# A change to a kernel

A Trainium2 kernel in Tile. Each change is traced through the code before it is run; then its result is given, and at the end why.

## The inputs

From the reference program:

~~~python
D_MODEL = 1024
BATCH = 1
SEQ = 1024
DEPTH = 1
SSM_HEADS = 16
SSM_HEAD_DIM = 64
SSM_WIDTH = SSM_HEADS * SSM_HEAD_DIM
SSM_GROUPS = 2
SSM_STATE = 128
CONV_WIDTH = 4
CHUNK = 128
CONV_DIM = SSM_WIDTH + 2 * SSM_GROUPS * SSM_STATE
ATT_HEADS = 16
ATT_HEAD_DIM = 64
ATT_WIDTH = ATT_HEADS * ATT_HEAD_DIM
Q_BLOCK = 128
MIX_WIDTH = SSM_WIDTH + ATT_WIDTH
D_FF = 4 * D_MODEL
SPLITS = [SSM_WIDTH,
          SSM_WIDTH + CONV_DIM,
          SSM_WIDTH + CONV_DIM + SSM_HEADS,
          SSM_WIDTH + CONV_DIM + SSM_HEADS + ATT_WIDTH,
          SSM_WIDTH + CONV_DIM + SSM_HEADS + 2 * ATT_WIDTH,
          SSM_WIDTH + CONV_DIM + SSM_HEADS + 3 * ATT_WIDTH]
IN_COLS = SPLITS[-1] + ATT_HEADS
DEEPNORM_ALPHA = (2.0 * DEPTH) ** 0.25
DEEPNORM_BETA = (8.0 * DEPTH) ** -0.25
LN_EPS = 1e-5
RMS_EPS = 1e-5
kernel_name = "hymba_ssd_fox_deepnorm_adaln"
_drawn_inputs = setup_inputs
def setup_inputs(seed: int = 0) -> dict:
    key = jax.random.key(seed)
    ks = jax.random.split(key, 24)
    f32 = jnp.float32
    nrm = lambda k, shape, s: jax.random.normal(k, shape, f32) * s
    dt0 = jnp.exp(jax.random.uniform(ks[6], (DEPTH, SSM_HEADS), f32,
                                     np.log(1e-3).astype(np.float32), np.log(1e-1).astype(np.float32)))
    return {
        "x": nrm(ks[0], (BATCH, SEQ, D_MODEL), 1.0),
        "c": nrm(ks[1], (BATCH, D_MODEL), 1.0),
        "w_ada": nrm(ks[2], (DEPTH, D_MODEL, 6 * D_MODEL), 0.5 * D_MODEL ** -0.5),
        "b_ada": nrm(ks[3], (DEPTH, 6 * D_MODEL), 0.01),
        "w_in": nrm(ks[4], (DEPTH, D_MODEL, IN_COLS), D_MODEL ** -0.5),
        "conv_w": nrm(ks[5], (DEPTH, CONV_WIDTH, CONV_DIM), CONV_WIDTH ** -0.5),
        "conv_b": nrm(ks[7], (DEPTH, CONV_DIM), 0.01),
        "dt_bias": dt0 + jnp.log(-jnp.expm1(-dt0)),
        "a_log": jnp.log(jax.random.uniform(ks[8], (DEPTH, SSM_HEADS), f32, 1.0, 16.0)),
        "d_skip": 1.0 + nrm(ks[9], (DEPTH, SSM_HEADS), 0.1),
        "ssm_norm_w": 1.0 + nrm(ks[10], (DEPTH, SSM_WIDTH), 0.05),
        "f_bias": jax.random.uniform(ks[11], (DEPTH, ATT_HEADS), f32, 1.0, 4.0),
        "attn_norm_w": 1.0 + nrm(ks[12], (DEPTH, ATT_WIDTH), 0.05),
        "w_out": nrm(ks[13], (DEPTH, MIX_WIDTH, D_MODEL), DEEPNORM_BETA * MIX_WIDTH ** -0.5),
        "ln1_g": 1.0 + nrm(ks[14], (DEPTH, D_MODEL), 0.05),
        "ln1_b": nrm(ks[15], (DEPTH, D_MODEL), 0.01),
        "w_ff_in": nrm(ks[16], (DEPTH, D_MODEL, D_FF), D_MODEL ** -0.5),
        "w_ff_out": nrm(ks[17], (DEPTH, D_FF, D_MODEL), DEEPNORM_BETA * D_FF ** -0.5),
        "ln2_g": 1.0 + nrm(ks[18], (DEPTH, D_MODEL), 0.05),
        "ln2_b": nrm(ks[19], (DEPTH, D_MODEL), 0.01),
    }
def setup_inputs(seed=0):
    import zlib
    import numpy as np
    out = dict(_drawn_inputs(seed))
    spreads = {}
    factors = {'b_ada': 3.593,
     'conv_b': 8.0,
     'ssm_norm_w': 3.402,
     'attn_norm_w': 3.369,
     'ln1_b': 5.587,
     'ln2_b': 5.694}
    for name, (base, spread) in spreads.items():
        noise = np.random.default_rng([zlib.crc32(name.encode()), seed]).standard_normal(out[name].shape)
        drawn = base * np.exp(spread * noise) if base else spread * noise
        out[name] = __import__('jax').numpy.asarray(drawn.astype(out[name].dtype))
    for name, factor in factors.items():
        out[name] = (out[name] * factor).astype(out[name].dtype)
    return out
~~~

## The kernel

This version passes the check below. Parts that the changes do not touch are left out, as marked.

~~~python
from contextlib import ExitStack, contextmanager
import concourse.bass as bass
import concourse.tile as tile
from concourse import mybir
from concourse.masks import make_identity
from concourse._compat import with_exitstack
F32 = mybir.dt.float32
F32R = mybir.dt.float32r
BF16 = mybir.dt.bfloat16
AF = mybir.ActivationFunctionType
ALU = mybir.AluOpType
PSUM = bass.MemoryType.PSUM
DRAM = bass.MemoryType.DRAM
P = 128
D = 1024
T = 1024
KT = D // P
TB = T // P
NH = 16
NPAIR = 8
NF = 32
ALPHA = 2.0 ** 0.25
LN_EPS = 1e-5
RMS_EPS = 1e-5
NEG = -1.0e30
TAPS = None
@with_exitstack
def layer_kernel(ctx, tc, x, xT, cols, rows3, w_ada, b_ada, w_in, w_dtf, w_out, ln_rows, w1, w2, out):
    nc = tc.nc
    def tap(name, t):
        if TAPS is not None and name in TAPS:
            shape = list(t.shape)
            o = nc.dram_tensor(f"tap_{name}", shape, F32, kind="ExternalOutput").ap()
            nc.sync.dma_start(out=o, in_=t)
    cst = ctx.enter_context(tc.tile_pool(name="cst", bufs=1))
    sb = ctx.enter_context(tc.tile_pool(name="sb", bufs=1))
    sm = ctx.enter_context(tc.tile_pool(name="sm", bufs=4))
    ps = ctx.enter_context(tc.tile_pool(name="ps", bufs=1, space=PSUM))
    dr = ctx.enter_context(tc.tile_pool(name="dr", bufs=1, space=DRAM))
    SLOTS = {"hx": 8, "qk": 8, "v": 4, "w": 3, "raw": 2, "P": 5, "pt": 4, "cum": 2, "misc": 3, "ex": 2}
    def T4(tag, name, dt=F32, shape=(P, 1024)):
        return sb.tile(list(shape), dt, name=name, tag=tag, bufs=SLOTS[tag])
    def R4(tag, name, shape=(P, 1024)):
        return T4(tag, name, F32R, shape)
    PB = {"mm": 1, "S": 2, "t": 2, "o": 1}
    def PT(tag, name, shape=(P, 512), dt=F32):
        return ps.tile(list(shape), dt, name=name, tag=tag, bufs=PB[tag])
    def mm(o, l, r, start, stop):
        nc.tensor.matmul(o, l, r, start=start, stop=stop)
    def load(o, i):
        return nc.sync.dma_start(out=o, in_=i)
    store = load
    @contextmanager
    def after(ins):
        with tc.issue_after(ins.ins):
            yield
    def split(raw, hi, lo, hi_eng="pool", scale=None, lo_eng="dve"):
# ... lines 58 to 69 left out
    identf = cst.tile([P, P], F32, name="identf")
    make_identity(nc, identf)
    identb = cst.tile([P, P], BF16, name="identb")
    nc.vector.tensor_copy(identb, identf)
    ones = cst.tile([P, P], F32, name="ones")
    nc.vector.memset(ones, 1.0)
    tri = cst.tile([P, P], F32, name="tri")
    nc.gpsimd.affine_select(tri, ones, pattern=[[1, P]], compare_op=ALU.is_ge, fill=0.0, base=0,
                            channel_multiplier=-1)
    maskf = cst.tile([P, P], F32, name="maskf")
# ... lines 80 to 82 left out
    maskb = cst.tile([P, P], BF16, name="maskb")
    nc.vector.tensor_copy(maskb, maskf)
    mhalf = cst.tile([P, 8], F32, name="mhalf")
    nc.vector.memset(mhalf, -0.5)
    sgn = cst.tile([P, 32], F32, name="sgn")
    nc.vector.memset(sgn[:, :16], 1.0)
    nc.vector.memset(sgn[:, 16:], -1.0)
    col = cst.tile([P, 156], F32, name="col")
# ... lines 91 to 97 left out
    c_act = cst.tile([P, KT], F32, name="c_act")
    nc.scalar.activation(c_act, col[:, 0:8], AF.Silu)
    SH1, SC1, G1, SH2, SC2, G2 = range(6)
    mod_t = cst.tile([P, 6, KT], F32, name="mod_t")
    def ada_sum(sec, j, tag, name):
        raw = T4(tag, "raw_ada", shape=(P, KT, P))
        load(raw, w_ada[sec * 8 + j])
        nc.gpsimd.tensor_tensor(raw, raw, c_act.unsqueeze(2).broadcast_to([P, KT, P]), op=ALU.mult)
        red = sb.tile([P, P], F32, name="ada_red", tag="q2", bufs=4)
        nc.vector.tensor_reduce(red, raw.rearrange("p k c -> p c k"), axis=mybir.AxisListType.X, op=ALU.add)
        return red
    hT = []
    marks = {}
    ADA_TAGS = ["P"] * 5 + ["pt"] * 4 + ["cum"] * 2 + ["P"] * 5
    HI_DVE = 5
    PE_ADA = 2
    def h_tile(j):
# ... lines 115 to 129 left out
        t = sb.tile([P, 2, T], F32R, name="h_hl", tag="hx", bufs=SLOTS["hx"])
        split(xt, t[:, 0, :], t[:, 1, :], "dve" if j >= HI_DVE else "act")
        hT.append((t[:, 0, :], t[:, 1, :]))
    g_rows = {}
    gsum = {}
    def ada_rest(sec, j):
# ... lines 136 to 138 left out
        if sec in (G1, G2):
            mm(pst, ones, red, True, True)
            if j == 0:
                gsum[sec] = dr.tile([P, 1024], F32, name=f"grow{sec}")
            g = sb.tile([P, P], F32, name="ada_g", tag="q2", bufs=4)
# ... lines 144 to 150 left out
    def ada_some(n):
        for g in pend:
            next(g, None)
        pend.clear()
        for _ in range(min(n, len(rest))):
            g = ada_rest(*rest.pop(0))
            next(g)
            pend.append(g)
    def w_prep(src, hi_eng="pool", tag="w"):
        raw = T4("raw", "raw_w", shape=(P, KT, P))
        ld = load(raw, src)
        w = []
        for kh in range(2):
            t = R4(tag, "w_hl", (P, 2, 4, P))
            split(raw[:, kh * 4:kh * 4 + 4, :], t[:, 0], t[:, 1], hi_eng)
            w.append(t)
        return w, ld
    def wk_(w, k):
        return w[k // 4][:, 0, k % 4, :], w[k // 4][:, 1, k % 4, :]
    def proj(w, half, M=P, o=None, tag="mm", ks=range(KT)):
        if o is None:
            o = PT(tag, "mm_ps")
        ts = slice(half * 512, half * 512 + 512)
        for k in ks:
            whi, wlo = wk_(w, k)
            mm(o[:M], whi, hT[k][0][:, ts], k == 0, False)
            mm(o[:M], whi, hT[k][1][:, ts], False, False)
            mm(o[:M], wlo, hT[k][0][:, ts], False, k == KT - 1)
        return o
    h_tile(0)
    dtf_w = T4("misc", "dtf_w", shape=(P, KT, 32))
    load(dtf_w, w_dtf)
    dtf_t = R4("misc", "dtf_hl", (P, 2, KT, 32))
    split(dtf_w, dtf_t[:, 0], dtf_t[:, 1], "dve")
    ZI, XI, QI, KI, VI = 0, 8, 20, 28, 36
# ... lines 186 to 188 left out
    row3 = cst.tile([P, 48], F32, name="row3")
    load(row3, rows3.partition_broadcast(P))
    dtfb = row3[:, 0:32]
    alog = row3[:, 32:48]
    dtf_raw = T4("misc", "dtf_raw")
    for half in range(2):
        o = proj([dtf_t[:, :, 0:4, :], dtf_t[:, :, 4:8, :]], half, 32, tag=("mm", "o")[half])
# ... lines 196 to 199 left out
    dtn = cst.tile([P, 8, 32], F32, name="dtn")
    nc.vector.tensor_tensor(dtn, tp, dtfb.unsqueeze(1).broadcast_to([P, 8, 32]), op=ALU.add)
    nc.vector.tensor_tensor(dtn, dtn, sgn.unsqueeze(1).broadcast_to([P, 8, 32]), op=ALU.mult)
    wk = T4("misc", "wk", shape=(P, 4, 256))
    u, s_, s2, q_ = (wk[:, i, :] for i in range(4))
    av = dtn.rearrange("p a b -> p (a b)")
# ... lines 206 to 217 left out
    an = cst.tile([P, 16], F32, name="an")
    nc.scalar.activation(an, alog, AF.Exp)
    al = T4("misc", "al", shape=(P, 8, 32))
    nc.vector.tensor_scalar(an, an, -1.0, None, op0=ALU.mult)
    nc.vector.tensor_tensor(al[:, :, :16], dtn[:, :, :16], an.unsqueeze(1).broadcast_to([P, 8, 16]), op=ALU.mult)
# ... lines 223 to 227 left out
    cs = cst.tile([P, 8, 32], F32, name="cs")
    tot = cst.tile([P, 8, 32], F32, name="tot")
    nc.vector.tensor_copy(tot, ttp)
    nc.vector.tensor_copy(cs, csp)
    dte = cst.tile([P, 8, 16], F32, name="dte")
    nc.vector.tensor_tensor(dte, tot[:, :, :16], cs[:, :, :16], op=ALU.subtract)
    nc.scalar.activation(dte, dte, AF.Exp)
    etot = cst.tile([P, 8, 16], F32, name="etot")
    nc.scalar.activation(etot, tot[:, :, :16], AF.Exp)
    rowd = dr.tile([32, T], F32, name="rowd")
    def row_form(first):
        rows = T4("misc", "rows")
        for hb in range(2):
            rp = PT("t", "r_ps")
            for b in range(4):
                nc.tensor.transpose(rp[:16, b * P:(b + 1) * P], cs[:, hb * 4 + b, first:first + 16], identf)
            nc.vector.tensor_copy(rows[:16, hb * 512:hb * 512 + 512], rp[:16])
        load(rowd[first:first + 16, :], rows[:16])
    row_form(0)
    def forget_rows():
        off = cst.tile([P, 8, 16], F32, name="off")
        nc.vector.tensor_copy(off[:, 0, :], tot[:, 0, 16:])
        for b in range(1, 7):
            nc.vector.tensor_tensor(off[:, b, :], off[:, b - 1, :], tot[:, b, 16:], op=ALU.add)
        nc.vector.tensor_tensor(cs[:, 1:, 16:], cs[:, 1:, 16:], off[:, 0:7, :], op=ALU.add)
        row_form(16)
# ... lines 254 to 273 left out
    def z_tile(i):
        w, _ = w_prep(w_in[ZI + i])
        z = T4("qk", "z_s")
        for half in range(2):
            o = proj(w, half, tag="t")
            nc.scalar.activation(z[:, half * 512:half * 512 + 512], o, AF.Silu)
        return z
    persist = ["P", "P", "P", "P", "P", "pt"]
    CT, BN, CBM = [], [], []
    def group_prep(g):
# ... lines 284 to 295 left out
        nc.vector.tensor_tensor(cbm, cbp, tri.unsqueeze(1).broadcast_to([P, 8, P]), op=ALU.mult)
        CT.append(cT)
        BN.append(bn)
        CBM.append(cbm)
    yd = dr.tile([16, P, T], F32, name="yd")
    def ssd(p, xs, z):
# ... lines 302 to 316 left out
        for b in range(7):
            for h in range(2):
                hs = slice(h * 64, h * 64 + 64)
                nc.vector.scalar_tensor_tensor(pv[:, b + 1, hs], pv[:, b, hs], etot[:, b, h0 + h:h0 + h + 1],
                                               stp[:, b, hs], op0=ALU.mult, op1=ALU.add)
        ea = T4("misc", "ea")
        for h in range(2):
            load(ea[h * 64:h * 64 + 64, :], rowd[h0 + h:h0 + h + 1, :].broadcast_to([64, T]))
# ... lines 325 to 346 left out
    FR_AT = 0
# ... lines 348 to 351 left out
    for p in range(NPAIR - 1):
        wn = w_prep(w_in[XI + p + 1])[0]
        ssd(p, *xz[p])
        xz.append((conv_tile(p + 1, "qk", "qk", wn), z_tile(p + 1)))
        if p == FR_AT:
            forget_rows()
# ... lines 358 to 360 left out
    def qkv(p, st):
        ws = [w_prep(w_in[QI + p])]
        yield
        for n, idx, scale in (("q", KI + p, 0.125), ("k", VI + p, 1.0), ("v", None, None)):
            w, _ = ws[-1]
            if idx is not None:
                ws.append(w_prep(w_in[idx]))
                marks["w"] = ws[-1][1]
                st[n] = ts = [R4("qk", f"{n}_st") for _ in range(2)]
            else:
                vT = T4("misc", "vT")
                st["v"] = []
            for half in range(2):
# ... lines 374 to 378 left out
                if idx is not None:
                    e = sm.tile([P, 512], F32, name="qk_e", tag="o_half", bufs=2)
# ... lines 381 to 390 left out
        for half in range(2):
# ... lines 392 to 397 left out
            nc.vector.tensor_tensor(vt[:, :, :, 64:128], o, vt[:, :, :, 0:64].bitcast(F32), op=ALU.subtract)
            st["v"].append(vt)
            yield
    def probs(st, h, g, cum):
        q1, k = st["q"][h], st["k"][h]
        q2 = st["q2"].pop((h, g))
        out = []
        for i in range(2):
            tb = 2 * g + i
            W = (tb + 1) * P
# ... lines 408 to 423 left out
            m = sm.tile([P, 4], F32, name="m", tag="m", bufs=6)
# ... lines 425 to 429 left out
            nc.gpsimd.tensor_scalar(pt, pt, m[:, 3:4], 1.0, op0=ALU.mult, op1=ALU.mult)
            out.append(pt)
        return out
    def swap(st, h, g):
        q1 = st["q"][h]
        t0 = 2 * g * P
        q2 = sb.tile([P, 256], F32R, name="q2", tag="q2", bufs=4)
        store(q2[0:64, :].bitcast(F32), q1[64:128, t0:t0 + 256].bitcast(F32))
        store(q2[64:128, :].bitcast(F32), q1[0:64, t0:t0 + 256].bitcast(F32))
        st.setdefault("q2", {})[h, g] = q2
# ... lines 440 to 459 left out
    def finish(p, g, o, yT):
        gs = slice(g * 256, g * 256 + 256)
        for h in range(2):
            mine = slice(h * 64, h * 64 + 64)
            other = slice(64 - h * 64, 128 - h * 64)
            ot = sm.tile([P, 256], F32, name="o_half", tag="o_2", bufs=2)
# ... lines 466 to 473 left out
    def mod_row(sec, tag, name):
        g = T4(tag, name)
        bb = T4("v", "b_row")
        load(g, gsum[sec])
        load(bb, b_ada[sec * 1024:(sec + 1) * 1024].unsqueeze(0).broadcast_to([P, 1024]))
        nc.vector.scalar_tensor_tensor(g, g, 1.0, bb, op0=ALU.add, op1=ALU.add)
        return g
    def row(i, tag, name):
        r = T4(tag, name) if tag != "hx" else sb.tile([P, 1024], F32, name=name, tag="hx", bufs=SLOTS["hx"])
        load(r, ln_rows[i:i + 1, :].broadcast_to([P, 1024]))
        return r
    def wout_prep(k, tag):
        raw = T4("raw", "raw_o")
        load(raw, w_out[k * P:(k + 1) * P, :])
        if tag == "hx":
            t = sb.tile([P, 2, 1024], F32R, name="wo_hl", tag="hx", bufs=SLOTS["hx"])
# ... lines 490 to 499 left out
    def y_block(part, tb, rtag):
        raw = T4(rtag, "y_raw", shape=(P, KT, P))
# ... lines 502 to 504 left out
        for kh in range(2):
            t = R4("w" if "last" not in marks or (part, tb, kh) == (1, 0, 1) else "P", "y_hl", (P, 2, 4, P))
            split(raw[:, kh * 4:kh * 4 + 4, :], t[:, 0], t[:, 1], "act", lo_eng="pool" if part else "dve")
            parts.append(t)
        nc.scalar.activation(raw, raw, AF.Square)
        red = sb.tile([P, P], F32, name="sq_red", tag="q2", bufs=4)
        nc.vector.tensor_reduce(red, raw.rearrange("p k t -> p t k"), axis=mybir.AxisListType.X, op=ALU.add)
        return [parts, red]
    def y_rms(y):
        o = PT("S" if "last" in marks else "t", "rms_ps", (P, 2))
        mm(o[:, 0:1], y[1], ones[:, 0:1], True, True)
        r = sm.tile([P, 2], F32, name="r_rms", tag="r_rms", bufs=4)
        nc.vector.tensor_scalar(r[:, 0:1], o[:, 0:1], 1.0 / 1024.0, RMS_EPS, op0=ALU.mult, op1=ALU.add)
        nc.gpsimd.tensor_tensor(r[:, 1:2], r[:, 0:1], mhalf[:, 0:1], op=ALU.pow)
        y[1] = r[:, 1:2]
    def out_mm(o, y, wo, half, ks):
        ds = slice(half * 512, half * 512 + 512)
        for k in ks:
            yhi, ylo = y[0][k // 4][:, 0, k % 4, :], y[0][k // 4][:, 1, k % 4, :]
            mm(o, yhi, wo[k][0][:, ds], k == 0, False)
            mm(o, yhi, wo[k][1][:, ds], False, False)
            mm(o, ylo, wo[k][0][:, ds], False, k == KT - 1)
    u0d = dr.tile([TB, P, D], F32, name="u0d")
    def out_ssm(part1):
# ... lines 529 to 533 left out
        for tb in range(TB):
            u = T4("misc", "u0")
            nxt = None
            for half in range(2):
# ... lines 538 to 551 left out
            y = nxt
            tags = ["qk"] * 4 + ["pt"] * 2 + ["v", "w"]
            if tb == 1:
                with after(marks["y", 0, 2]):
                    part1["wo"] = [wout_prep(8 + k, tags[k]) for k in range(2)]
            if "last" in marks:
                with after(marks["y", 0, min(tb + 1, TB - 1)]):
                    k = len(part1["wo"])
                    part1["wo"] += [wout_prep(8 + i, tags[i]) for i in range(k, min(k + WO_STEP, KT))]
            if tb == Y1_AT:
                part1["y"] = y_block(1, 0, "cum")
    PIECES = {p: (0, 3, 1, 3) for p in range(NPAIR)}
    PIECES[6] = (2, 2, 3, 1)
    PIECES[7] = (0, 1, 2, 3)
    WO_STEP = 3
    Y1_AT = 5
    SSD_AT = 3
    QK_DONE = 13
    Q_DONE = 9
    part1 = {}
    sts = [dict() for _ in range(NPAIR)]
    for i, _ in enumerate(qkv(0, sts[0])):
        if i == SSD_AT:
            ssd(NPAIR - 1, *xz[NPAIR - 1])
            ada_some(1)
    units = [(p, g, h) for p in range(NPAIR) for g in range(4) for h in range(2)]
    cums = {}
    ys = {}
    def start(unit):
        p, g, h = unit
        if g == 0 and h == 0:
            for hh in range(2):
                cum = T4("cum", "cumrow")
                marks["cum"] = load(cum, rowd[16 + 2 * p + hh:17 + 2 * p + hh, :].broadcast_to([P, T]))
                cums[hh] = cum
            ys[p] = T4("misc", "y_attT")
        return probs(sts[p], h, g, cums[h])
    done = {}
    def fills():
        for p in range(1, NPAIR):
            done[p] = 0
            for _ in qkv(p, sts[p]):
                done[p] += 1
                yield
            done[p] = 99
        yield from out_ssm(part1)
    fill = fills()
    def fill_to(p, count):
        while done.get(p, 0) < count:
            next(fill)
    swap(sts[0], 0, 0)
    swap(sts[0], 1, 0)
    pts = start(units[0])
    ops = None
    for n, (p, g, h) in enumerate(units):
        if g == 3 and h == 1 and p + 1 < NPAIR:
            fill_to(p + 1, QK_DONE if p + 1 < NPAIR - 1 else 99)
        if n + 2 < len(units):
            p2, g2, h2_ = units[n + 2]
            if g2 == 0 and h2_ == 0:
                fill_to(p2, Q_DONE)
            swap(sts[p2], h2_, g2)
        nxt = start(units[n + 1]) if n + 1 < len(units) else None
        for _ in range(PIECES[p][g]):
            next(fill, None)
        if g == 0 and h == 0 and p:
            fill_to(p, 99)
        if h == 0:
            ops = PT("o", "o_ps", (P, 2, 256))
        weigh(sts[p], h, g, pts, ops[:, h, :])
        if h == 1:
            finish(p, g, ops, ys[p])
            if g in (1, 3) or p == 7:
                ada_some(2)
        pts = nxt
    g2t = cst.tile([P, 8], F32, name="g2t")
    b2t = cst.tile([P, 8], F32, name="b2t")
    nc.vector.scalar_tensor_tensor(g2t, mod_t[:, SC2, :], 1.0, l1t[:, 0:8], op0=ALU.add, op1=ALU.mult)
    nc.vector.scalar_tensor_tensor(b2t, mod_t[:, SC2, :], 1.0, l1t[:, 8:16], op0=ALU.add, op1=ALU.mult)
    nc.vector.tensor_tensor(b2t, b2t, mod_t[:, SH2, :], op=ALU.add)
    def norm(u, o=None, act=False):
        st = sm.tile([P, 2, 6], F32, name="bn", tag="bn", bufs=2)
        mv = sm.tile([P, 4], F32, name="mv", tag="mv", bufs=2)
        for i in range(2):
            ds = slice(i * 512, i * 512 + 512)
            if o is not None:
                nc.vector.tensor_tensor(u[:, ds], u[:, ds], o[i], op=ALU.add)
            nc.vector.bn_stats(st[:, i, :], u[:, ds])
        nc.vector.bn_aggr(mv[:, 0:2], st)
        nc.vector.tensor_scalar(mv[:, 2:3], mv[:, 1:2], LN_EPS, None, op0=ALU.add)
        nc.gpsimd.tensor_tensor(mv[:, 3:4], mv[:, 2:3], mhalf[:, 0:1], op=ALU.pow)
        if act is None:
            return mv
        if act:
            nc.vector.scalar_tensor_tensor(mv[:, 2:3], mv[:, 0:1], -1.0, mv[:, 3:4], op0=ALU.mult, op1=ALU.mult)
            nc.scalar.activation(u, u, AF.Identity, bias=mv[:, 2:3], scale=mv[:, 3:4])
        else:
            nc.vector.tensor_scalar(u, u, mv[:, 0:1], mv[:, 3:4], op0=ALU.subtract, op1=ALU.mult)
    for _ in fill:
        pass
    wo = part1["wo"]
    g1row = mod_row(G1, "v", "g1row")
    x2d = dr.tile([TB, P, D], F32, name="x2d")
    def add(eng, o, a, b):
        eng.tensor_tensor(o, a, b, op=ALU.add)
    def sub(eng, o, a, b):
        eng.tensor_tensor(o, a, b, op=ALU.subtract)
    def HX(name, dt=F32, shape=(P, 4, 512)):
        return sb.tile(list(shape), dt, name=name, tag="hx", bufs=SLOTS["hx"])
    hb_hl = {o: [HX("h2_hl", F32R, (P, 2, 2, 512)) for _ in range(2)] for o in (1, 2, 3)}
    hf = [HX("h2_f") for _ in range(2)]
    t2f, t3f = (T4("ex", n, shape=(P, 4, 512)) for n in ("h2_t2", "h2_t3"))
    def to_h2(tb, u):
        js = slice(tb % 4 * P, (tb % 4 + 1) * P)
        eng = nc.vector if tb >= TB - 2 else nc.gpsimd
        hts = []
        for hb in range(2):
            tp = PT("S", "t_ps")
            for b in range(4):
                k = hb * 4 + b
                nc.tensor.transpose(tp[:, b * P:(b + 1) * P], u[:, k * P:(k + 1) * P], identf)
            if tb < 4:
                ht = hf[hb][:, :, js]
            else:
                ht = sm.tile([P, 4, P], F32, name="h2_t", tag="o_half", bufs=2)
            for b in range(4):
                k = hb * 4 + b
                nc.scalar.activation(ht[:, b, :], tp[:, b * P:(b + 1) * P], AF.Identity, bias=b2t[:, k:k + 1],
                                     scale=g2t[:, k:k + 1])
            hts.append(ht)
            o = (1, 2)[hb] if tb < 4 else (None, 3)[hb]
            if o:
                for i in range(2):
                    t = hb_hl[o][i]
                    split(ht[:, 2 * i:2 * i + 2, :], t[:, :, 0, js], t[:, :, 1, js], "act")
        if tb >= 4:
            b12, b22 = hts
            t1, t4 = hf[0][:, :, js], hf[1][:, :, js]
            sub(eng, t1, b12, t1)
            sub(eng, t3f[:, :, js], b22, b12)
            sub(eng, t2f[:, :, js], b22, t1)
            sub(eng, t4, t4, t2f[:, :, js])
        store(x2d[tb], u)
    y = part1["y"]
    y_rms(y)
    before = None
    for tb in range(TB):
        ynext = y_block(1, tb + 1, "cum") if tb + 1 < TB else None
        u = T4("misc", "u1")
        load(u, u0d[tb])
        xt = T4("raw", "x_t")
        load(xt, x[tb * P:(tb + 1) * P, :])
        for half in range(2):
            ds = slice(half * 512, half * 512 + 512)
            o = PT(("mm", "o", "t", "t")[(2 * tb + half) % 4], "mm_ps")
            out_mm(o, y, wo, half, range(KT))
            if half == 1 and ynext is not None:
                y_rms(ynext)
            nc.vector.scalar_tensor_tensor(u[:, ds], o, y[1], u[:, ds], op0=ALU.mult, op1=ALU.add)
            (nc.vector if tb == TB - 1 else nc.gpsimd).tensor_tensor(u[:, ds], u[:, ds], g1row[:, ds], op=ALU.mult)
            nc.vector.scalar_tensor_tensor(u[:, ds], xt[:, ds], ALPHA, u[:, ds], op0=ALU.mult, op1=ALU.add)
        norm(u)
        if before is not None:
            to_h2(*before)
        before = (tb, u)
        y = ynext
    NP = NF // 2
    NS = NP - 2
    DOUBLES = (2, 2, 2, 1)
    adr = [dr.tile([7, P, 2, 512], F32, name=f"ad{i}") for i in range(NS // 2)]
    adl = dr.tile([4, P, 1024], F32, name="adl")
    def hop(o, k):
        t = hb_hl[o]
        if len(t) == 2:
            return t[k // 2][:, k % 2, 0, :], t[k // 2][:, k % 2, 1, :]
        return t[k][:, 0, :], t[k][:, 1, :]
    def h_split(o, src, tags):
        hb_hl[o] = []
        for k in range(4):
            t = R4(tags[k], "h2_s", (P, 2, 512))
            split(src(k), t[:, 0, :], t[:, 1, :], "act")
            hb_hl[o].append(t)
    optags = ["P", "P", "v", "P", "w", "P", "v", "P"]
    opn = [0]
    def w1_ops(n):
        tags = ("v", "w") if n == 0 else (("raw", "cum")[n % 2],) * 2
        r = []
        for i in range(2):
            t = T4(tags[i], "raw_w", shape=(P, KT, P))
            with after(marks["y", 1, 7]):
                load(t, w1[2 * n + i])
            r.append(t)
        a11, a12, a21, a22 = r[0][:, 0:4, :], r[0][:, 4:8, :], r[1][:, 0:4, :], r[1][:, 4:8, :]
        def op(src):
            t = R4(optags[opn[0] % len(optags)] if opn[0] >= 14 else "P", "w_op", (P, 2, 4, P))
            opn[0] += 1
            split(src, t[:, 0], t[:, 1], "act")
            return t
        yield 1, op(a11)
        yield 2, op(a12)
        s3 = sm.tile([P, 4, P], F32, name="w_s3", tag="o_half", bufs=2)
        sub(nc.gpsimd, s3, a11, a21)
        add(nc.gpsimd, a21, a21, a22)
        sub(nc.gpsimd, a11, a21, a11)
        sub(nc.gpsimd, a12, a12, a11)
        yield 5, op(a21)
        yield 6, op(a11)
        yield 4, op(a22)
        yield 7, op(s3)
        yield 3, op(a12)
    class Pair:
        def __init__(self, n):
            self.n = n
            self.w = w1_ops(n)
            if n < 2:
                zv = None
                self.bank = {b: PT(t, "f_ps") for b, t in zip("XY", (("mm", "o"), ("t", "t"))[n])}
            elif n % 2 == (n < 7):
                xy, zv = PT("S", "f_ps", (P, 1024)), PT("S", "f_ps", (P, 1024))
                self.bank = {"X": xy[:, :512], "Y": xy[:, 512:], "Z": zv[:, :512], "V": zv[:, 512:]}
            else:
                self.bank = {b: PT(t, "f_ps") for b, t in zip("XYZV", ("mm", "o", "t", "t"))}
            self.e = T4("ex", "f_e", shape=(P, 4, 512))
            self.c = HX("a_c")
            self.s = None
        def product(self, bank, first, last):
            o = self.bank[bank]
            i, w = next(self.w)
            for k in range(4):
                bhi, blo = hop(i, k)
                whi, wlo = w[:, 0, k, :], w[:, 1, k, :]
                for m, (l, r) in enumerate(((whi, bhi), (whi, blo), (wlo, bhi))):
                    nc.tensor.matmul(o, l, r, start=first and k == 0 and m == 0, stop=last and k == 3 and m == 2,
                                     skip_group_check=True)
        def run(self, steps):
            bank, c = self.bank, self.c
            p1, p5, u2, u3 = (self.e[:, i, :] for i in range(4))
            def square(i):
                nc.vector.scalar_tensor_tensor(c[:, i, :], c[:, i, :], 0.0, c[:, i, :], op0=ALU.max, op1=ALU.mult)
            for st in steps:
                if st == 1:
                    self.product("X", True, False)
                    nc.scalar.copy(p1, bank["X"])
                elif st == 2:
                    self.product("Y", True, True)
                    add(nc.vector, c[:, 0, :], bank["Y"], p1)
                    square(0)
                elif st == 5:
                    self.product("Z", True, False)
                    nc.scalar.copy(p5, bank["Z"])
                elif st == 6:
                    self.product("X", False, False)
                    nc.scalar.copy(u2, bank["X"])
                elif st == 4:
                    self.product("V", True, True)
                elif st == 7:
                    self.product("X", False, True)
                    nc.scalar.copy(u3, bank["X"])
                    add(nc.vector, c[:, 1, :], bank["V"], u3)
                    square(1)
                    add(nc.vector, c[:, 2, :], p5, u3)
                    square(2)
                elif st == 3:
                    self.product("Z", False, True)
                    add(nc.vector, c[:, 3, :], bank["Z"], u2)
                    square(3)
                    self.out()
        def out(self):
            n, c = self.n, self.c
            if n >= NS:
                f = 2 * (n - NS)
                for i, (ff, th) in enumerate(((0, 0), (1, 0), (1, 1), (0, 1))):
                    store(adl[f + ff, :, th * 512:th * 512 + 512], c[:, i, :])
                return
            ad, at = adr[n // 2], n % 2
            store(ad[0:3, :, at, :].rearrange("o p c -> p o c"), c[:, 0:3, :])
            s, t = (T4("misc", "a_s", shape=(P, 2, 512)) for _ in range(2))
            a11, a12, a22, a21 = (c[:, i, :] for i in range(4))
            add(nc.gpsimd, s[:, 0, :], a21, a22)
            sub(nc.gpsimd, s[:, 1, :], s[:, 0, :], a11)
            store(ad[3:5, :, at, :].rearrange("o p c -> p o c"), s)
            sub(nc.gpsimd, t[:, 0, :], a11, a21)
            sub(nc.gpsimd, t[:, 1, :], a12, s[:, 1, :])
            store(ad[5:7, :, at, :].rearrange("o p c -> p o c"), t)
    ORDER = (1, 2, 5, 6, 4, 7, 3)
    first = [Pair(0), Pair(1)]
    for p in first:
        p.run(ORDER[:2])
    to_h2(*before)
    for p in first:
        zv = PT("S", "f_ps", (P, 1024))
        p.bank.update(Z=zv[:, :512], V=zv[:, 512:])
    h_split(5, lambda k: hf[0][:, k, :], ["qk"] * 4)
    h_split(6, lambda k: t2f[:, k, :], ["qk"] * 4)
    h_split(4, lambda k: hf[1][:, k, :], ["v", "v", "w", "w"])
    h_split(7, lambda k: t3f[:, k, :], ["pt"] * 4)
    for p in first:
        p.run(ORDER[2:])
    for n in range(2, NP):
        Pair(n).run(ORDER)
    AD = {1: 0, 2: 1, 4: 2, 5: 3, 6: 4, 7: 5, 3: 6}
    wtags = ["raw", "raw", "cum", "cum", "w", "w", "w"]
    wn = [0]
    w2r = w2.rearrange("(n i p) d -> p i n d", i=2, p=P)
    def w2_double(d, gate):
        r = {}
        for key, i, h in ((11, 0, 0), (21, 1, 0), (22, 1, 1), (12, 0, 1)):
            if key == 12:
                t = T4("ex", "raw_w2", shape=(P, 2, 512))
            else:
                t = T4(wtags[wn[0] % len(wtags)], "raw_w2", shape=(P, 2, 512))
                wn[0] += 1
            with after(marks["y", 1, 7]):
                load(t, w2r[:, i, 2 * d:2 * d + 2, h * 512:h * 512 + 512])
            if gate:
                g = g2row[:, h * 512:h * 512 + 512].unsqueeze(1).broadcast_to([P, 2, 512])
                nc.gpsimd.tensor_tensor(t, t, g, op=ALU.mult)
            r[key] = t
        return r
    def pieces(r):
        yield 1, r[11]
        yield 2, r[21]
        t2 = HX("w2_t2", F32, (P, 2, 512))
        sub(nc.gpsimd, r[11], r[12], r[11])
        sub(nc.gpsimd, t2, r[22], r[11])
        yield 6, t2
        yield 5, r[11]
        sub(nc.gpsimd, r[12], r[22], r[12])
        yield 7, r[12]
        yield 3, r[22]
        sub(nc.gpsimd, r[21], r[21], t2)
        yield 4, r[21]
    DEST = {1: 11, 2: 11, 6: 12, 5: 22, 7: 22, 3: 12, 4: 21}
    C = {}
    resd = dr.tile([4, P, 4, 512], F32, name="resd")
    QUAD = (11, 12, 21, 22)
    atags = ["pt", "P"]
    d0 = 0
    for gi, gd in enumerate(DOUBLES):
        last = gi == len(DOUBLES) - 1
        ds_ = range(d0, d0 + gd)
        d0 += gd
        its = [pieces(w2_double(d, last)) for d in ds_]
        xb = [PT("S", "s_ps", (P, 1024)) for _ in range(2)]
        for step in range(7):
            ops = []
            for d, it in zip(ds_, its):
                i, src = next(it)
                bhl = [R4("qk", "w2_op", (P, 2, 512)) for _ in range(2)]
                split(src, bhl[0], bhl[1], "act")
                al_ = T4("v", "a_ld", shape=(P, 2, 512))
                load(al_, adr[d][AD[i]])
                ahl = [R4(t, "a_op", (P, 2, 512)) for t in atags]
                split(al_, ahl[0], ahl[1], "act")
                ops.append((ahl, bhl))
            if i in (2, 5):
                yb = [PT(t, "y_ps") for t in ("mm", "o", "t", "t")]
            q = DEST[i]
            new = q not in C
            if new:
                C[q] = HX("c_acc")
            for j in range(4):
                js = slice(j * P, (j + 1) * P)
                x = i in (1, 6, 7, 4)
                oh = xb[j // 2][:, j % 2 * 512:j % 2 * 512 + 512] if x else yb[j]
                todo = [(l, r) for ahl, bhl in ops for n in range(2)
                        for l, r in ((ahl[0][:, n, js], bhl[0][:, n, :]), (ahl[0][:, n, js], bhl[1][:, n, :]),
                                     (ahl[1][:, n, js], bhl[0][:, n, :]))]
                for m, (l, r) in enumerate(todo):
                    nc.tensor.matmul(oh, l, r, start=m == 0 and i in (1, 2, 5), stop=m == len(todo) - 1 and i in (4, 2, 3),
                                     skip_group_check=True)
                if x and j % 2 == 0:
                    continue
                src = xb[j // 2] if x else yb[j]
                c = C[q][:, j - 1:j + 1, :].rearrange("p j c -> p (j c)") if x else C[q][:, j, :]
                if new:
                    nc.scalar.copy(c, src)
                else:
                    add(nc.vector, c, c, src)
        if gi == 0:
            with after(marks["y", 1, 7]):
                ln1g = row(0, "misc", "ln1g")
                ln1b = row(1, "misc", "ln1b")
            nc.gpsimd.tensor_scalar(ln1g, ln1g, ALPHA, 1.0, op0=ALU.mult, op1=ALU.mult)
            nc.gpsimd.tensor_scalar(ln1b, ln1b, ALPHA, 1.0, op0=ALU.mult, op1=ALU.mult)
            for tb in range(TB):
                x2 = T4("misc", "x2")
                load(x2, x2d[tb])
                nc.gpsimd.tensor_tensor(x2, x2, ln1g, op=ALU.mult)
                nc.gpsimd.tensor_tensor(x2, x2, ln1b, op=ALU.add)
                for h in range(2):
                    store(resd[tb // 4 * 2 + h, :, tb % 4, :], x2[:, h * 512:h * 512 + 512])
        if gi == len(DOUBLES) - 3:
            with after(marks["y", 1, 7]):
                g2row = mod_row(G2, "misc", "g2row")
                ln2g = row(2, "misc", "ln2g")
                ln2b = row(3, "misc", "ln2b")
        if gi == len(DOUBLES) - 2:
            for q in (11, 22, 12, 21):
                h = q % 10 - 1
                rs = HX("res")
                load(rs, resd[QUAD.index(q)])
                g = g2row[:, h * 512:h * 512 + 512].unsqueeze(1).broadcast_to([P, 4, 512])
                nc.gpsimd.tensor_tensor(C[q], C[q], g, op=ALU.mult)
                add(nc.gpsimd, C[q], C[q], rs)
    fa, fw = [], []
    for i in range(4):
        al_ = T4("v", "a_ld")
        load(al_, adl[i])
        ahl = [R4(t, "a_op") for t in atags]
        split(al_, ahl[0], ahl[1], "act")
        fa.append(ahl)
        f = 2 * NS + i
        rw = T4(wtags[wn[0] % len(wtags)], "raw_w2")
        wn[0] += 1
        with after(marks["y", 1, 7]):
            load(rw, w2[f * P:(f + 1) * P, :])
        nc.gpsimd.tensor_tensor(rw, rw, g2row, op=ALU.mult)
        whl = [R4("qk", "w2_op") for _ in range(2)]
        split(rw, whl[0], whl[1], "act")
        fw.append(whl)
    def norm2(us, oh):
        st = sm.tile([P, 2, 6], F32, name="bn", tag="bn", bufs=2)
        mv = sm.tile([P, 4], F32, name="mv", tag="mv", bufs=2)
        for i in range(2):
            add(nc.vector, us[i], us[i], oh[i])
            nc.vector.bn_stats(st[:, i, :], us[i])
        nc.vector.bn_aggr(mv[:, 0:2], st)
        nc.vector.tensor_scalar(mv[:, 2:3], mv[:, 1:2], LN_EPS, None, op0=ALU.add)
        nc.gpsimd.tensor_tensor(mv[:, 3:4], mv[:, 2:3], mhalf[:, 0:1], op=ALU.pow)
        return mv
    for tb in range(TB):
        ts = slice(tb * P, (tb + 1) * P)
        us = [C[q][:, tb % 4, :] for q in ((11, 12) if tb < 4 else (21, 22))]
        last = tb == TB - 1
        oh = [PT("S", "s_ps"), PT("S", "s_ps")]
        for half in range(2):
            ds = slice(half * 512, half * 512 + 512)
            for i in range(4):
                mm(oh[half], fa[i][0][:, ts], fw[i][0][:, ds], i == 0, False)
                mm(oh[half], fa[i][0][:, ts], fw[i][1][:, ds], False, False)
                mm(oh[half], fa[i][1][:, ts], fw[i][0][:, ds], False, i == 3)
        mv = norm2(us, oh)
        if not last:
            nc.vector.scalar_tensor_tensor(mv[:, 2:3], mv[:, 0:1], -1.0, mv[:, 3:4], op0=ALU.mult, op1=ALU.mult)
        for h, u in enumerate(us):
            ds = slice(h * 512, h * 512 + 512)
            if last:
                nc.vector.scalar_tensor_tensor(u, u, mv[:, 0:1], ln2g[:, ds], op0=ALU.subtract, op1=ALU.mult)
                nc.vector.scalar_tensor_tensor(u, u, mv[:, 3:4], ln2b[:, ds], op0=ALU.mult, op1=ALU.add)
            else:
                eng = (nc.gpsimd, nc.vector)[h]
                nc.scalar.activation(u, u, AF.Identity, bias=mv[:, 2:3], scale=mv[:, 3:4])
                eng.tensor_tensor(u, u, ln2g[:, ds], op=ALU.mult)
                eng.tensor_tensor(u, u, ln2b[:, ds], op=ALU.add)
            store(out[ts, ds], u)
_OUTS = [((1024, 1024), "float32")]
def prepare(inputs):
    import numpy as np
    n = {k: np.asarray(v) for k, v in inputs.items()}
    cc = np.ascontiguousarray
    def cols(w, first, count):
        return w[:, first:first + count * 128].reshape(8, 128, count, 128).transpose(2, 1, 0, 3)
    x = n["x"][0]
    w_in = n["w_in"][0]
    zc, xb, dtc, qc = 0, 1024, 2560, 2576
    fc = qc + 3 * 1024
    order = np.concatenate([cols(w_in, zc, 8), cols(w_in, xb, 12), cols(w_in, qc, 24)], axis=0)
    w_dtf = np.concatenate([w_in[:, dtc:dtc + 16], w_in[:, fc:fc + 16]], axis=1)
    t8 = lambda v: v.reshape(-1, 128).T
    return {
        "x": cc(x),
        "xT": cc(x.T),
        "cols": cc(np.concatenate([
            t8(n["c"][0]), t8(n["b_ada"][0]), n["conv_w"][0].reshape(4, 12, 128).transpose(2, 1, 0).reshape(128, 48),
            t8(n["conv_b"][0]), t8(np.repeat(n["d_skip"][0], 64)), t8(n["ssm_norm_w"][0]), t8(n["attn_norm_w"][0]),
            t8(n["ln1_g"][0]), t8(n["ln1_b"][0])], axis=1)),
        "rows3": cc(np.concatenate([n["dt_bias"][0], n["f_bias"][0], n["a_log"][0]])),
        "w_ada": cc(cols(n["w_ada"][0], 0, 48)),
        "b_ada": cc(n["b_ada"][0]),
        "w_in": cc(order),
        "w_dtf": cc(w_dtf.reshape(8, 128, 32).transpose(1, 0, 2)),
        "w_out": cc(n["w_out"][0]),
        "ln_rows": cc(np.stack([n["ln1_g"][0], n["ln1_b"][0], n["ln2_g"][0], n["ln2_b"][0]])),
        "w1": cc(cols(n["w_ff_in"][0], 0, 32)),
        "w2": cc(n["w_ff_out"][0]),
    }
def kernel(**inputs):
    import concourse.bacc as bacc
# ... lines 1041 to 1044 left out
    for name, a in laid.items():
        arrays[f"in_{name}_dram"] = a
        args.append(nc.dram_tensor(f"in_{name}_dram", a.shape, mybir.dt.from_np(a.dtype), kind="ExternalInput").ap())
    for i, (shape, dtype) in enumerate(_OUTS):
        args.append(nc.dram_tensor(f"out_{i}_dram", shape, F32, kind="ExternalOutput").ap())
# ... lines 1050 to 1054 left out
~~~

## The check

Each version is built for the chip and then run in the instruction-level simulator with its race detector on. The run must end, and the outputs must be finite and agree with the reference within bounds. A version can fail by a data race, a semaphore race, a deadlock, NaN or inf, wrong values, a read of memory that it has not written, or a refusal by the build. The simulator fills memory that was never written with NaN and refuses most reads of bytes that still belong to an earlier tile. Tile gives a tile its slot at its first write; tiles of one tag take their slots in the order in which the code first writes them, while other ready work may be reordered; a deadlock over slots is found when the kernel is built.

## Change 1, to the kernel above

~~~diff
--- before.py
+++ after.py
@@ -763,6 +763,7 @@
         def __init__(self, n):
             self.n = n
             self.w = w1_ops(n)
+            self.ready = []
             if n < 2:
                 zv = None
                 self.bank = {b: PT(t, "f_ps") for b, t in zip("XY", (("mm", "o"), ("t", "t"))[n])}
@@ -776,7 +777,7 @@
             self.s = None
         def product(self, bank, first, last):
             o = self.bank[bank]
-            i, w = next(self.w)
+            i, w = self.ready.pop(0) if self.ready else next(self.w)
             for k in range(4):
                 bhi, blo = hop(i, k)
                 whi, wlo = w[:, 0, k, :], w[:, 1, k, :]
@@ -837,6 +838,8 @@
     first = [Pair(0), Pair(1)]
     for p in first:
         p.run(ORDER[:2])
+    for p in first:
+        p.ready.append(next(p.w))
     to_h2(*before)
     for p in first:
         zv = PT("S", "f_ps", (P, 1024))
~~~

### Trace

1. The hunks, in order.
   - Hunk 1 gives each `Pair` an empty list, `self.ready`.
   - Hunk 2 makes `product` take `(i, w)` from that list before calling `next(self.w)`.
   - Hunk 3 runs one `next(p.w)` for each of pairs 0 and 1 before `to_h2(*before)`, here tb = 7. It moves the generator code from after `yield 2` up to `yield 5`: the `w_s3` tile (pool `sm`, tag `o_half`, bufs=2), three in-place GpSimd operations on the raw weights, and `op(a21)` (tag `P`, `SLOTS["P"]` = 5).

2. Is the product sequence preserved? For pairs 0 and 1, `run(ORDER[:2])` consumes yields 1 and 2 with `ready` empty. The prefetch stores `(5, op(a21))`. `run(ORDER[2:])` starts with step 5, and `product("Z", ...)` pops it. Step 6 then finds the list empty and calls `next`, which gives 6, then 4, 7 and 3. Later pairs never fill the list. The index and weight pairing is unchanged, so this closes.

3. Do the moved in-place operations damage the first operands? `sub(nc.gpsimd, s3, a11, a21)` comes after `op(a11)` and `op(a12)` in code order, within the same generator. Tile tracks the write-after-read on a11 and a12. The operands are SBUF fp32 on GpSimd, which is legal. Closed.

4. Which `P` tiles are live? `opn[0]` stays below 14 over pairs 0 and 1, so all 14 operands use tag `P`. First-write order is now:
   - 1, 2: a11 and a12 of pair 0
   - 3, 4: a11 and a12 of pair 1
   - 5: op5 of pair 0
   - 6: op5 of pair 1
   - 7 to 10: op6, op4, op7, op3 of pair 0
   - 11 to 14: op6, op4, op7, op3 of pair 1

   Tiles 1 to 4 are released by products 1 and 2, which do not need tb = 7: `hb_hl[1]` and `hb_hl[2]` are filled for tb < 4. Tiles 5 and 6 therefore find slots.

5. What happens to `o_half`? It has two slots. For tb >= 4, `to_h2` also takes `ht = sm.tile([P, 4, P], F32, name="h2_t", tag="o_half", bufs=2)`, twice. The order used to be h2_t(hb0), h2_t(hb1), s3 of pair 0, s3 of pair 1. It is now s3 of pair 0, s3 of pair 1, h2_t(hb0), h2_t(hb1). Both slots go to the s3 tiles once tb = 6's tiles are released. The question is whether both s3 tiles can be released before h2_t(hb1) is written.

6. The only reader of s3 is `yield 7, op(s3)`. For pair 0 that is `P` tile 9. Live `P` tiles are then at most 5, 6, 7, 8 and 9, exactly five, and tiles 7 and 8 read only raw weights. So pair 0's s3 can be split and released without tb = 7, given that other ready work may be reordered. h2_t(hb0) can take that slot. The first half closes.

7. h2_t(hb1) needs another slot. h2_t(hb0) cannot give it back, because `sub(eng, t3f[:, :, js], b22, b12)` reads b12 together with b22, and b22 is h2_t(hb1). The slot must come from pair 1's s3, whose reader writes `P` tile 13. Tile 13 needs at least eight of tiles 1 to 12 released, so four of tiles 5 to 12 beyond tiles 1 to 4.

8. Which of those can be released without b22?
   - Product 5 of pair 0 reads `h_split(5, ... hf[0])`. Its update `sub(eng, t1, b12, t1)` needs only b12, so tile 5 may go.
   - Product 6 reads t2f, written by `sub(eng, t2f[:, :, js], b22, t1)`: blocked.
   - Product 4 reads hf[1], whose update subtracts that t2f: blocked.
   - Product 7 reads t3f: blocked.
   - Product 3 reads `hb_hl[3]`, whose tb = 7 columns are split from hts[1]: blocked.
   - Product 5 of pair 1 writes the second `zv`, tag `S`, bufs 2. One `S` slot holds the hb1 transpose, waiting for its activation into h2_t(hb1). The other goes to pair 0's `zv`. It is blocked as well.

   So only tile 5 is released, tile 10 takes its slot, and tiles 6 to 10 fill all five. Even with tile 6 released, tile 11 would take that slot and tile 12 would stop.

9. The cycle is: h2_t(hb1) waits for pair 1's s3, which waits for `P` tile 13. That waits for tiles 7 to 10, held until their products run, and those wait for b22, which is h2_t(hb1). The omitted body of `split` cannot break it, since `split` must read s3 and write tile 13.

10. Remaining place: raw weights. Pair 0 holds `v` and `w` raws, pair 1 two `cum` raws. They were already allocated at step 1, and the prefetch adds no raw tile. Nothing new arises.

11. Weighing. Numerics and product order hold. The slot cycle over `o_half` and `P` exists on every schedule, because first writes within a tag keep code order. The forecast is that slot allocation finds it during the build, before any value is computed.

Verdict before the run: it deadlocks (chance of passing: 4 in 100).

### Result

The version deadlocked.

~~~text
DeadlockException: Deadlock detected!
Tile raw_w_10366 (needed by I-10367, InstDMACopy from kernel.py::51) is waiting for a slot of tag 'cum' of pool 'sb' (bufs=2); all of that tag's slots are held by raw_w_9909, raw_w_9911.
Tile raw_w_10507 (needed by I-10508, InstDMACopy from kernel.py::51) is waiting for a slot of tag 'raw' of pool 'sb' (bufs=2); all of that tag's slots are held by raw_w_10227, raw_w_10229.
Tile f_e_9866 (needed by I-9891, InstTensorCopy from kernel.py::795) is waiting for a slot of tag 'ex' of pool 'sb' (bufs=2); all of that tag's slots are held by h2_t2_8998, h2_t3_8999.
Tile h2_t_9977 (needed by I-9978, InstActivation from kernel.py::679) is waiting for a slot of tag 'o_half' of pool 'sm' (bufs=2); all of that tag's slots are held by h2_t_9967, w_s3_9954.
Tile f_ps_9992 (needed by I-10131, InstMatmult from kernel.py::785) is waiting for a slot of tag 'S' of pool 'ps' (bufs=2); all of that tag's slots are held by f_ps_9991, t_ps_9972.
Tile w_op_10144 (needed by I-10145, InstTensorCopy from kernel.py::62) is waiting for a slot of tag 'P' of pool 'sb' (bufs=5); all of that tag's slots are held by w_op_10054, w_op_10070, w_op_10085, w_op_10105, w_op_9959.
If the tiles on a line above must be live at the same time, raise bufs= for their tag or give some of them another tag.
  line 1053, in kernel: with tile.TileContext(nc, schedule_with_timeline_sim=True) as tc:
~~~

## Trying a fix

Step 9 already finds this cycle: h2_t_9977 waits for the o_half slot of w_s3_9954, and w_op_10144 waits for one of five P slots, held by w_op_9959 and four blocked operands. The early s3 write in w1_ops is the part that this fix takes out of the prefetch.

~~~diff
--- before.py
+++ after.py
@@ -750,10 +750,10 @@
         yield 1, op(a11)
         yield 2, op(a12)
-        s3 = sm.tile([P, 4, P], F32, name="w_s3", tag="o_half", bufs=2)
-        sub(nc.gpsimd, s3, a11, a21)
         add(nc.gpsimd, a21, a21, a22)
         sub(nc.gpsimd, a11, a21, a11)
         sub(nc.gpsimd, a12, a12, a11)
         yield 5, op(a21)
+        s3 = sm.tile([P, 4, P], F32, name="w_s3", tag="o_half", bufs=2)
+        sub(nc.gpsimd, s3, a22, a11)
         yield 6, op(a11)
         yield 4, op(a22)
~~~

Both h2_t tiles of tb = 7 now precede both s3 tiles in o_half, while op5 stays prefetched. After the updates, a22 - a11 equals a22 - (a21 + a22 - a11), the old a11 - a21, with only extra fp32 rounding. No space is added. At worst pair 1's op5 holds one P slot throughout pair 0, leaving four that its products recycle in order. The rounding and some slot order behind omitted lines remain small risks. Chance of passing: 90 in 100.

The patched version passed the check.

The run confirms that the build finishes and outputs stay within bounds; the patched version was not run on a chip. The patch cures the fault for the check and keeps the prefetch of operand 5 for both pairs. It gives up the early `w_s3` subtraction, and every pair now takes s3 from updated weights, with slightly different rounding. No other printed place needs the same mending.

## Why change 1 failed

The deciding rule is that tiles of one tag are first written in code order; it comes from the statement of the check. A tile moved earlier takes its slot earlier, even when its last reader depends on the call it passed. In the passing kernel `to_h2(*before)` ran before the `w_s3` line for both pairs, so the two `h2_t` tiles of tb = 7 came first in `o_half`.

On a chip. The build stops while the instructions are being ordered, so no program exists and nothing reaches a chip.

The trace in hindsight. Right, and by the real cause. Steps 5 to 8 decided it: the reported holders match `h2_t`(hb0), pair 1's `w_s3`, and `P` tiles 6 to 10, with tile 11 waiting.

Step 9 overstates: "That waits for tiles 7 to 10". Tile 13 needs eight earlier releases; with tiles 1 to 5 gone, three more of 6 to 12 suffice. None comes, so the cycle stands.

The trace left out the `ex` wait: `f_e_9866` needs a slot held by `h2_t2_8998` or `h2_t3_8999`, so pair 0's copy of bank X, and with it product 6, is held a second way.

The failing run settles the reordering assumed in step 6, since pair 0's `w_s3` did leave its slot. The patched version passed with operand 5 still prefetched for both pairs, so no second fault was hidden. `split` is partly left out, but only its reading of the source and writing of the operand were used.

To carry over. When a prefetch moves a generator past a call that shares a tag with it, list that tag's first writes in the new order and follow each earlier holder to its last reader. Count whether that reader's own destination tile can get a slot without the moved-over call finishing.
